# Opening of the first phase: modulation group 0 fetched and applied in two column halves, with the first key and index-query products rearranged around them

A Trainium2 kernel in Tile, reviewed for correctness before it was run.

## The reference

~~~python
import math
import jax, jax.numpy as jnp
from jax import lax
import numpy as np
D_MODEL = 2048
BATCH = 1
SEQ = 512
DEPTH = 1
HEAD_DIM = 64
A_HEADS = 16
A_KV_HEADS = 2
WINDOW = 128
BLOCK = 128
B_HEADS = 16
KV_RANK = 256
IDX_HEADS = 16
IDX_DIM = 64
TOPK_MAX = 256
NUM_BUCKETS = 32
MAX_DISTANCE = 128
D_FF = 5632
CONV_WIDTH = 3
EPS = 1e-6
NEG_INF = -1e30
IDX_SCALE = IDX_DIM ** -0.5 * IDX_HEADS ** -0.5
MIX_WIDTH = (A_HEADS + B_HEADS) * HEAD_DIM
A_Q = A_HEADS * HEAD_DIM
A_KV = A_KV_HEADS * HEAD_DIM
B_Q = B_HEADS * HEAD_DIM
I_Q = IDX_HEADS * IDX_DIM
IN_WIDTH = A_Q + 2 * A_KV + B_Q + KV_RANK + I_Q + IDX_DIM + IDX_HEADS
SPLIT_POINTS = (
    A_Q,
    A_Q + A_KV,
    A_Q + 2 * A_KV,
    A_Q + 2 * A_KV + B_Q,
    A_Q + 2 * A_KV + B_Q + KV_RANK,
    A_Q + 2 * A_KV + B_Q + KV_RANK + I_Q,
    A_Q + 2 * A_KV + B_Q + KV_RANK + I_Q + IDX_DIM,
)
kernel_name = "hymba_swa_dsa_convffn_adaln"
def rms_norm(x, g):
    xf = x.astype(jnp.float32)
    y = xf * lax.rsqrt(jnp.mean(xf * xf, axis=-1, keepdims=True) + EPS)
    return (y * g.astype(jnp.float32)).astype(x.dtype)
def rel_bucket(dist):
    n = jnp.maximum(dist, 0)
    max_exact = NUM_BUCKETS // 2
    nf = jnp.maximum(n, 1).astype(jnp.float32)
    large = max_exact + (jnp.log(nf / max_exact) / math.log(MAX_DISTANCE / max_exact)
                         * (NUM_BUCKETS - max_exact)).astype(jnp.int32)
    large = jnp.minimum(large, NUM_BUCKETS - 1)
    return jnp.where(n < max_exact, n, large)
def swa_attention(q, k, v, sinks, rel_table):
    Bsz, T, H, D = q.shape
    nblk = T // BLOCK
    G = H // A_KV_HEADS
    qb = q.reshape(Bsz, nblk, BLOCK, A_KV_HEADS, G, D)
    pad = ((0, 0), (BLOCK, 0), (0, 0), (0, 0))
    kp = jnp.pad(k, pad).reshape(Bsz, nblk + 1, BLOCK, A_KV_HEADS, D)
    vp = jnp.pad(v, pad).reshape(Bsz, nblk + 1, BLOCK, A_KV_HEADS, D)
    kb = jnp.concatenate([kp[:, :-1], kp[:, 1:]], axis=2)
    vb = jnp.concatenate([vp[:, :-1], vp[:, 1:]], axis=2)
    s = jnp.einsum('bnqkgd,bnskd->bnkgqs', qb, kb).astype(jnp.float32) * (D ** -0.5)
    i = jnp.arange(BLOCK, dtype=jnp.int32)[:, None]
    j = jnp.arange(2 * BLOCK, dtype=jnp.int32)[None, :]
    dist = i + BLOCK - j
    in_window = (dist >= 0) & (dist < WINDOW)
    key_pos = jnp.arange(nblk, dtype=jnp.int32)[:, None, None] * BLOCK - BLOCK + j[None]
    valid = in_window[None] & (key_pos >= 0)
    bias = jnp.transpose(rel_table[rel_bucket(dist)], (2, 0, 1))
    bias = bias.reshape(A_KV_HEADS, G, BLOCK, 2 * BLOCK).astype(jnp.float32)
    s = jnp.where(valid[None, :, None, None], s + bias[None, None], NEG_INF)
    sink = sinks.astype(jnp.float32).reshape(A_KV_HEADS, G)[None, None, :, :, None, None]
    m = jnp.maximum(jnp.max(s, axis=-1, keepdims=True), sink)
    e = jnp.exp(s - m)
    p = e / (jnp.sum(e, axis=-1, keepdims=True) + jnp.exp(sink - m))
    o = jnp.einsum('bnkgqs,bnskd->bnqkgd', p.astype(v.dtype), vb)
    return o.reshape(Bsz, T, H * D)
def dsa_attention(q, c_kv, w_uk, w_uv, q_idx, k_idx, w_idx, rel_table):
    Bsz, T, H, D = q.shape
    nblk = T // BLOCK
    topk = min(TOPK_MAX, T // 4)
    scale = D ** -0.5
    key_pos = jnp.arange(T, dtype=jnp.int32)
    def one_block(blk):
        start = blk * BLOCK
        qpos = start + jnp.arange(BLOCK, dtype=jnp.int32)
        qi = lax.dynamic_slice_in_dim(q_idx, start, BLOCK, axis=1)
        wi = lax.dynamic_slice_in_dim(w_idx, start, BLOCK, axis=1)
        qb = lax.dynamic_slice_in_dim(q, start, BLOCK, axis=1)
        dots = jnp.einsum('bqhd,bsd->bqhs', qi, k_idx).astype(jnp.float32)
        index_score = jnp.einsum('bqh,bqhs->bqs', wi.astype(jnp.float32),
                                 jax.nn.relu(dots)) * IDX_SCALE
        causal = key_pos[None, :] <= qpos[:, None]
        index_score = jnp.where(causal[None], index_score, NEG_INF)
        _, sel = lax.top_k(index_score, topk)
        c_sel = jax.vmap(lambda ck, ix: ck[ix])(c_kv, sel)
        q_lat = jnp.einsum('bqhd,hrd->bqhr', qb, w_uk)
        s = jnp.einsum('bqhr,bqkr->bqhk', q_lat, c_sel).astype(jnp.float32) * scale
        dist = qpos[None, :, None] - sel
        bias = jnp.moveaxis(rel_table[rel_bucket(dist)], -1, 2).astype(jnp.float32)
        s = jnp.where((dist >= 0)[:, :, None, :], s + bias, NEG_INF)
        p = jax.nn.softmax(s, axis=-1).astype(c_sel.dtype)
        o_lat = jnp.einsum('bqhk,bqkr->bqhr', p, c_sel)
        o = jnp.einsum('bqhr,hrd->bqhd', o_lat, w_uv)
        return o.reshape(Bsz, BLOCK, H * D)
    out = lax.map(one_block, jnp.arange(nblk, dtype=jnp.int32))
    return jnp.transpose(out, (1, 0, 2, 3)).reshape(Bsz, T, H * D)
def conv_ffn(h, w_up, conv_w, conv_b, w_down):
    u, g = jnp.split(h @ w_up, 2, axis=-1)
    u = lax.conv_general_dilated(
        u, conv_w[:, None, :], window_strides=(1,), padding=((CONV_WIDTH - 1, 0),),
        dimension_numbers=('NWC', 'WIO', 'NWC'), feature_group_count=D_FF) + conv_b
    return (jax.nn.silu(u) * g) @ w_down
def setup_inputs(seed: int = 0) -> dict:
    key = jax.random.key(seed)
    ks = jax.random.split(key, 20)
    f32 = jnp.float32
    nrm = lambda k, shape, s: jax.random.normal(k, shape, f32) * s
    return {
        "x": nrm(ks[0], (BATCH, SEQ, D_MODEL), 1.0),
        "c": nrm(ks[1], (BATCH, D_MODEL), 1.0),
        "w_mod": nrm(ks[2], (DEPTH, D_MODEL, 6 * D_MODEL), D_MODEL ** -0.5),
        "b_mod": nrm(ks[3], (DEPTH, 6 * D_MODEL), 0.02),
        "norm_attn": 1.0 + nrm(ks[4], (DEPTH, D_MODEL), 0.02),
        "w_in": nrm(ks[5], (DEPTH, D_MODEL, IN_WIDTH), D_MODEL ** -0.5),
        "attn_sinks": nrm(ks[6], (DEPTH, A_HEADS), 0.5),
        "kv_norm": 1.0 + nrm(ks[7], (DEPTH, KV_RANK), 0.02),
        "w_uk": nrm(ks[8], (DEPTH, B_HEADS, KV_RANK, HEAD_DIM), KV_RANK ** -0.5),
        "w_uv": nrm(ks[9], (DEPTH, B_HEADS, KV_RANK, HEAD_DIM), KV_RANK ** -0.5),
        "rel_bias": nrm(ks[10], (NUM_BUCKETS, A_HEADS + B_HEADS), 0.3),
        "w_out": nrm(ks[11], (DEPTH, MIX_WIDTH, D_MODEL), MIX_WIDTH ** -0.5),
        "norm_ffn": 1.0 + nrm(ks[12], (DEPTH, D_MODEL), 0.02),
        "w_up": nrm(ks[13], (DEPTH, D_MODEL, 2 * D_FF), D_MODEL ** -0.5),
        "conv_w": nrm(ks[14], (DEPTH, CONV_WIDTH, D_FF), CONV_WIDTH ** -0.5),
        "conv_b": nrm(ks[15], (DEPTH, D_FF), 0.02),
        "w_down": nrm(ks[16], (DEPTH, D_FF, D_MODEL), D_FF ** -0.5),
        "norm_final": 1.0 + nrm(ks[17], (D_MODEL,), 0.02),
    }
def reference(x, c, w_mod, b_mod, norm_attn, w_in, attn_sinks, kv_norm, w_uk, w_uv,
              rel_bias, w_out, norm_ffn, w_up, conv_w, conv_b, w_down, norm_final):
    Bsz, T, _ = x.shape
    rel_a = rel_bias[:, :A_HEADS]
    rel_b = rel_bias[:, A_HEADS:]
    c_act = jax.nn.silu(c)
    for l in range(DEPTH):
        mod = c_act @ w_mod[l] + b_mod[l]
        sh1, sc1, g1, sh2, sc2, g2 = [m[:, None, :] for m in jnp.split(mod, 6, axis=-1)]
        h = rms_norm(x, norm_attn[l]) * (1.0 + sc1) + sh1
        qa, ka, va, qb, ckv, qi, ki, wi = jnp.split(h @ w_in[l], SPLIT_POINTS, axis=-1)
        qa = qa.reshape(Bsz, T, A_HEADS, HEAD_DIM)
        ka = ka.reshape(Bsz, T, A_KV_HEADS, HEAD_DIM)
        va = va.reshape(Bsz, T, A_KV_HEADS, HEAD_DIM)
        qb = qb.reshape(Bsz, T, B_HEADS, HEAD_DIM)
        ckv = rms_norm(ckv, kv_norm[l])
        qi = qi.reshape(Bsz, T, IDX_HEADS, IDX_DIM)
        out_a = swa_attention(qa, ka, va, attn_sinks[l], rel_a)
        out_b = dsa_attention(qb, ckv, w_uk[l], w_uv[l], qi, ki, wi, rel_b)
        mix = jnp.concatenate([out_a, out_b], axis=-1) @ w_out[l]
        x = x + g1 * mix
        h = rms_norm(x, norm_ffn[l]) * (1.0 + sc2) + sh2
        x = x + g2 * conv_ffn(h, w_up[l], conv_w[l], conv_b[l], w_down[l])
    return rms_norm(x, norm_final)
_drawn_inputs = setup_inputs
def setup_inputs(seed=0):
    import zlib
    import numpy as np
    out = dict(_drawn_inputs(seed))
    spreads = {}
    factors = {'norm_attn': 5.738,
     'attn_sinks': 38.955,
     'kv_norm': 8.0,
     'norm_ffn': 4.123,
     'conv_b': 6.907,
     'norm_final': 8.224}
    for name, (base, spread) in spreads.items():
        noise = np.random.default_rng([zlib.crc32(name.encode()), seed]).standard_normal(out[name].shape)
        drawn = base * np.exp(spread * noise) if base else spread * noise
        out[name] = __import__('jax').numpy.asarray(drawn.astype(out[name].dtype))
    for name, factor in factors.items():
        out[name] = (out[name] * factor).astype(out[name].dtype)
    return out
~~~

## The kernel before

This version passed the check below.

Parts that the change does not touch are left out, as marked.

~~~python
from contextlib import ExitStack, contextmanager
import concourse.bass as bass
import concourse.tile as tile
from concourse import mybir
from concourse.masks import make_identity
from concourse._compat import with_exitstack
F32 = mybir.dt.float32
F32R = mybir.dt.float32r
AF = mybir.ActivationFunctionType
OP = mybir.AluOpType
PSUM = bass.MemoryType.PSUM
DRAM = bass.MemoryType.DRAM
P = 128
T = 512
D = 2048
KT = D // P
NB = T // P
FF = 5632
FT = FF // P
HEADS = 16
NEG = 1e30
EPS = 1e-6
TOPK = 128
KEYW = 4 * P + 80
AHEAD_LOAD = 5
RAW, PAIRS = 5, 3
AHEAD_SPLIT = 3
@with_exitstack
def hybrid_trunk(ctx, tc, xT, cT, wm, bm, nrm, wik, wiq, wi1, sinks, kvn, wuk, wuv, rel, onehot,
# ... lines 30 to 48 left out
    const = ctx.enter_context(tc.tile_pool(name="const", bufs=1))
    ringc = tc.tile_pool(name="ring", bufs=1, side="right")
    ring = ringc.__enter__()
    big = ctx.enter_context(tc.tile_pool(name="big", bufs=1))
# ... lines 53 to 57 left out
    def whole(name):
        return [Pieces([big.tile([P, 4, T], F32R, tag=f"b{'hl'[i]}{j}", name=f"{name}{'hl'[i]}{j}")
                        for j in range(4)]) for i in range(2)]
    h1h, h1l = whole("h1")
    psp = ctx.enter_context(tc.tile_pool(name="psum", bufs=1, space=PSUM))
    banks = {"acc": 2, "sc": 3, "tp": 2, "o": 1}
    sc_turn = [0]
    def bank(tag, name, shape=(P, T)):
# ... lines 66 to 68 left out
        return psp.tile(list(shape), F32, tag=tag, bufs=banks.get(tag, 1), name=name)
# ... lines 70 to 76 left out
    dram = ctx.enter_context(tc.tile_pool(name="scratch", bufs=1, space=DRAM))
    identr = const.tile([P, P], F32R, name="identr")
    ones = const.tile([P, P], F32, name="ones")
# ... lines 80 to 83 left out
    epsc = const.tile([P, 9], F32, name="epsc")[:, 0:1]
    pool.memset(epsc, EPS)
    def load_const(ap, shape, name):
        t = const.tile(shape, F32, name=name)
        pool.dma_start(t, ap)
        return t
    first = {n: (const.tile(shape, F32, name=n), ap) for n, ap, shape in (
# ... lines 91 to 93 left out
    rel_sb = const.tile([33, 32], F32, name="rel_sb")
    pool.memset(rel_sb[32:33], -NEG)
    pool.dma_start(rel_sb[0:32], rel)
    ixc = tc.tile_pool(name="ix", bufs=1)
    ix = ixc.__enter__()
    qi = [ix.tile([P, T], F32, tag=f"m{i}", name=f"qi{i}") for i in range(8)]
    cact = c_sb
    cpad = ix.tile([P, KT, 32], F32, name="cpad")
    pool.memset(cpad, 0.0)
    onepad = const.tile([P, 32], F32, name="onepad")
    pool.memset(onepad, 0.0)
    pool.memset(onepad[:, 0:1], 1.0)
    mod = const.tile([P, 24, 4], F32, name="mod")
    a1 = const.tile([P, KT], F32, name="a1")
    a2 = const.tile([P, KT], F32, name="a2")
    def mcol(v, dt):
        if v < 2:
            return mod[:, dt // 2, 2 * v + dt % 2: 2 * v + dt % 2 + 1]
# ... lines 112 to 116 left out
    nsink = const.tile([P, HEADS], F32, name="nsink")
    mixd = [dram.tile([P, T], F32, name=f"mixd{i}") for i in range(KT)]
    biasd = dram.tile([32, 2, 1024], F32, name="biasd")
# ... lines 120 to 123 left out
    def pair_tile(name):
        return ring.tile([P, 2, 512], F32, tag="two", bufs=PAIRS, name=name)
    def load_raw(src, name):
        t = ring.tile([P, 512], F32, tag="raw", bufs=RAW, name=name)
# ... lines 128 to 130 left out
    def split(raw, lo, n, name):
        hi_t = ring.tile([P, 512], F32R, tag="whi", bufs=4, name=f"{name}h")
        lo_t = ring.tile([P, 512], F32R, tag="wlo", bufs=4, name=f"{name}l")
        act.copy(hi_t[:, :n], raw[:, lo:lo + n])
        low_by[0].tensor_tensor(lo_t[:, :n], raw[:, lo:lo + n], hi_t[:, :n].bitcast(F32), OP.subtract)
        return hi_t, lo_t
    def mm3(ps, wh, wl, ah, al, start, stop):
        pe.matmul(ps, wh, ah, start=start, stop=False)
        pe.matmul(ps, wh, al, start=False, stop=False)
        pe.matmul(ps, wl, ah, start=False, stop=stop)
    def keep_busy(n, name, src):
        ps = bank("o", name)
        for i in range(n):
# ... lines 144 to 146 left out
    def rstd_parts(accs, n, name, get, diag, nb=NB, busy=0):
        ps = get(f"{name}s")
        for b in range(nb):
            for i, a in enumerate(accs):
                pe.matmul(ps[:, b:b + 1], a[:, P * b:P * b + P], ones[:, 0:1],
                          start=i == 0, stop=i == len(accs) - 1)
        if busy:
            keep_busy(busy, f"{name}b", accs[0])
        r = const.tile([P, NB], F32, tag="rms", bufs=1, name=f"{name}r")
        act.activation(r[:, 0:nb], ps[:, 0:nb], AF.Sqrt, bias=epsc, scale=1.0 / n)
        dve.reciprocal(r[:, 0:nb], r[:, 0:nb])
        for b in range(nb):
            dve.tensor_scalar(diag[:, P * b:P * b + P], ident, r[:, b:b + 1], None, OP.mult)
        yield
        out = get(name)
        for b in range(nb):
            pe.matmul(out[:, P * b:P * b + P], ones, diag[:, P * b:P * b + P], start=True, stop=True)
        yield out
    def modulate(hi_t, lo_t, xk, a, b):
        act.activation(hi_t, xk, AF.Identity, bias=b, scale=a)
        act.activation(xk, xk, AF.Identity, bias=b, scale=a)
        dve.tensor_tensor(lo_t, xk, hi_t.bitcast(F32), OP.subtract)
    def split_to(hi_t, lo_t, full, keep=False):
        hi = act.copy(hi_t, full)
        if keep:
            tc.keep_in_program_order(hi)
        dve.tensor_tensor(lo_t, full, hi_t.bitcast(F32), OP.subtract)
    def mod_load(g, q, mp, bufs):
        t = mp.tile([P, 4, 512], F32, tag="mraw", bufs=bufs, name=f"mraw{g}_{q}")
        sp.dma_start(t, wm[g, q])
        return t
    def mod_acc(accs, t, kt):
        acc = accs[kt % len(accs)]
        if kt < len(accs):
            tc.keep_in_program_order(dve.tensor_scalar(acc, t, cact[:, kt:kt + 1], None, OP.mult))
        else:
            tc.keep_in_program_order(dve.scalar_tensor_tensor(acc, t, cact[:, kt:kt + 1], acc, OP.mult, OP.add))
    def mod_rows(ps, t, q, start, stop):
        for k in range(4):
            pe.matmul(ps[32 * k:32 * k + 32], cpad[:, 4 * q + k], t[:, k], start=start, stop=stop)
    def mod_cols(ps, accs):
        for i in range(4):
            for a in accs:
                pe.matmul(ps[:, i:i + 1], a[:, P * i:P * i + P], ones[:, 0:1],
                          start=a is accs[0], stop=a is accs[-1])
    def mod_accs(g, mp, bufs, n=1):
        return [mp.tile([P, 512], F32, tag=f"macc{i}", bufs=1 if i else bufs, name=f"macc{g}_{i}") for i in range(n)]
# ... lines 194 to 198 left out
    def ahead(gen, n):
        while True:
            with later(-n):
                if next(gen, StopIteration) is StopIteration:
                    return
            yield
    def mod_gen(groups, load, depth, mp, get, behind=0, bufs=1):
        pieces = [(g, kt) for g in groups for kt in range(KT)]
        tiles = [load(*x) for x in pieces[:depth - 1]]
        due = []
        def columns(g, acc):
            ps = get(f"mps{g}")
            mod_cols(ps, acc)
            return lambda: tc.keep_in_program_order(
                dve.tensor_tensor(mod[:, g], ps[:, 0:4], bm_sb[:, g], OP.add))
        for i, (g, kt) in enumerate(pieces):
            if due and i > due[0][0]:
                if bufs == 1:
                    yield
                middle.append(columns(*due.pop(0)[1:]))
            if i + depth - 1 < len(pieces):
                tiles.append(load(*pieces[i + depth - 1]))
            if kt == 0:
                acc = mod_accs(g, mp, bufs)
            mod_acc(acc, tiles.pop(0), kt)
            if kt == KT - 1:
                due.append((i + behind, g, acc))
            yield
        for _ in range(behind):
# ... lines 228 to 232 left out
    middle = []
    def start(gen, delay=0, low=False):
        def run():
            for _ in range(delay):
                yield
            yield from gen
        (idle if low else active).append(run())
    paced = []
    def pace(gen, every):
        paced.append([gen, every, pe.cols])
    def run_paced(all_of=False):
        for e in list(paced):
            while all_of or pe.cols >= e[2]:
                e[2] += e[1]
                if next(e[0], StopIteration) is StopIteration:
                    paced.remove(e)
                    break
    def run_middle():
        todo = list(middle)
        middle.clear()
        for f in todo:
            f()
    def step():
        run_middle()
        for group in (active, idle):
            for g in list(group):
                if next(g, StopIteration) is StopIteration:
                    group.remove(g)
        run_paced()
    def finish_all():
        run_paced(True)
        while active or idle or middle:
            step()
    class Raw:
        def __init__(self, src, name):
            self.src, self.name, self.t = src.rearrange("p a b -> p (a b)"), name, {}
        def load(self, part):
            if part not in self.t:
                x, name = self.src[:, 512 * part:512 * part + 512], f"{self.name}_{part}"
                self.t[part] = load_raw(x, name)
    class Slot:
        def __init__(self, raw, part, mm, after=None):
            self.raw, self.part, self.mm, self.after, self.w = raw, part, mm, after, None
        def load(self):
            self.raw.load(self.part)
        def split(self):
            if self.w is None:
                self.load()
                self.w = split(self.raw.t[self.part], 0, 512, f"{self.raw.name}_{self.part}")
    def unit_slots(src, name, ps_of, acts, after):
        raw = Raw(src, f"{name}r")
        box = {}
        def mm(s):
            def f(w, ks=range(4)):
                if "ps" not in box:
                    box["ps"] = ps_of(name)
                ah, al = acts()
                for k in ks:
                    kt = 4 * s + k
                    c = slice(P * k, P * k + P)
                    mm3(box["ps"], w[0][:, c], w[1][:, c], ah[:, kt], al[:, kt], kt == 0, kt == KT - 1)
            return f
        return [Slot(raw, s, mm(s), (lambda: after(box["ps"])) if s == 3 else None) for s in range(4)]
    def drive(slots, lo, hi, halves=False, ahead=AHEAD_LOAD):
        for i in range(lo, hi):
            for j in range(i, min(i + ahead + 1, len(slots))):
                slots[j].load()
            for j in range(i, min(i + min(ahead, AHEAD_SPLIT) + 1, len(slots))):
                slots[j].split()
            if halves:
                slots[i].mm(slots[i].w, range(2))
# ... lines 304 to 309 left out
            if slots[i].after:
                slots[i].after()
    keys = ["ckv0", "ckv1", "ka", "va", "ki"]
    key_ps = {"ki": ki_ps}
    with tc.tile_pool(name="ph0", bufs=1) as p0:
        xn = [p0.tile([P, 4, T], F32, name=f"xn{i}") for i in range(4)]
        ORD = (["c_sb"],["sink_sb"],["bm_sb","nrm_sb"])
        fetched = {}
        def fetch_mod(j, lo=0, hi=4):
            for q in range(lo, hi):
                fetched[j, q] = mod_load(j, q, p0, 4)
        def fetch_keys(j):
            t = p0.tile([P, 2, KEYW], F32, tag="kraw", bufs=2, name=f"wik{j}")
            sp.dma_start(t, wik[j])
            fetched["k", j] = t
        def fetch_qi(j):
            src = wiq[j].rearrange("p a b -> p (a b)")
            for i in range(2):
                fetched["q", j, i] = load_raw(src[:, 512 * i:512 * i + 512], f"wiq{j}_{i}")
            t = pair_tile(f"wiq{j}_2")
            sp.dma_start(t, src[:, 1024:].rearrange("p (a b) -> p a b", a=2))
            for i in range(2):
                fetched["q", j, 2 + i] = t[:, i]
        maccs, mrows, maccs0 = {}, {}, []
        by_pe = [[0,1,2,3],[0,1,2,3]]+[[3],[2,3]]*3
        def fill(n):
            for _ in range(n):
                m = fill.at
                if m == 16 * 8:
                    return
                fill.at += 1
                j, kt = divmod(m, KT)
                q = kt // 4
                if q in by_pe[j]:
                    if kt % 4 == 3:
                        if j not in mrows:
                            mrows[j] = bank("acc", f"mrow{j}")
                        mod_rows(mrows[j], fetched[j, q], q, q == by_pe[j][0], q == by_pe[j][-1])
                    continue
                k = (kt - 4 * sum(i < q for i in by_pe[j]))
                if k == 0:
                    maccs[j] = mod_accs(j, p0, 2, 1 + (j == 0))
                accs = maccs[j]
                if k < len(accs):
                    dve.tensor_scalar(accs[k], fetched[j, q][:, kt % 4], cact[:, kt:kt + 1], None, OP.mult)
                else:
                    acc = accs[k % len(accs)]
                    dve.scalar_tensor_tensor(acc, fetched[j, q][:, kt % 4], cact[:, kt:kt + 1], acc, OP.mult, OP.add)
        fill.at = 0
        cps, kws = {}, {}
        def split0(j):
            raw = fetched["k", j]
            ws = [split(raw[:, k], 0, 512, f"wik{j}_{k}") for k in range(2)]
            view = raw[:, :, 512:]
            wkh = p0.tile([P, 2, 80], F32R, tag="wkh", bufs=2, name=f"wkh{j}")
            wkl = p0.tile([P, 2, 80], F32R, tag="wkl", bufs=2, name=f"wkl{j}")
            split_to(wkh, wkl, view)
            kws[j] = ws, wkh, wkl
        sp.dma_start(xn[0], xT[0])
        for n in ORD[0]:
            sp.dma_start(*first[n])
        sp.dma_start(xn[1], xT[1])
        for n in ORD[1]:
            sp.dma_start(*first[n])
        for i in range(2, 4):
            sp.dma_start(xn[i], xT[i])
        for n in ORD[2]:
            sp.dma_start(*first[n])
        fetch_mod(0)
        fetch_keys(0)
        act.activation(cact, c_sb, AF.Silu)
        act.activation(nsink[:, 0:1], epsc, AF.Sqrt)
        dve.tensor_copy(cpad[:, :, 0], cact)
        split0(0)
        srow = bank("tp", "srow")
        for kt in range(KT):
            xk = xn[kt // 4][:, kt % 4]
            sq = qi[kt % 8]
            if kt % 4 < 3:
                act.activation(sq, xk, AF.Square)
            else:
                dve.tensor_tensor(sq, xk, xk, OP.mult)
            pe.matmul(srow[32 * (kt % 4):32 * (kt % 4) + 32], onepad, sq, start=kt < 4, stop=kt >= 12)
        sums = qi[0]
        act.copy(sums, srow)
        rs = p0.tile([P, T], F32, name="rs1")
        rs_ps = rstd_of([sums], D, "rs1ps", lambda n: bank("tp", n), qi[6])
        for kt in range(2):
            dve.tensor_tensor(xn[0][:, kt], xn[0][:, kt], rs_ps, OP.mult)
        act.copy(rs, rs_ps)
        for i, n in enumerate(keys[:4]):
            key_ps[n] = bank("sc" if i < 3 else "o", n)
        def cols0(j):
            accs = list(maccs.get(j, []))
            if j in mrows:
                if accs:
                    dve.tensor_tensor(accs[0], mrows[j], accs[0], OP.add)
                else:
                    accs = mod_accs(j, p0, 2)
                    act.copy(accs[0], mrows[j])
            cps[j] = bank("acc", f"mps{j}", (P, 4))
            maccs0[:] = accs
            mod_cols(cps[j], accs)
        def post0(j):
            dve.tensor_tensor(mod[:, j], cps[j], bm_sb[:, j], OP.add)
            dve.scalar_tensor_tensor(a1[:, 2 * j:2 * j + 2], mod[:, j, 2:4], 1.0,
                                     nrm_sb[:, 0, 2 * j:2 * j + 2], OP.add, OP.mult)
            for kt in (2 * j, 2 * j + 1):
                xk = xn[kt // 4][:, kt % 4]
                a = a1[:, kt:kt + 1]
                if j:
                    dve.scalar_tensor_tensor(xk, xk, a, rs, OP.mult, OP.mult)
                    a = 1.0
                act.activation(h1h[:, kt], xk, AF.Identity, bias=mcol(0, kt), scale=a)
                act.activation(xk, xk, AF.Identity, bias=mcol(0, kt), scale=a)
        def lo0(j):
            for kt in (2 * j, 2 * j + 1):
                xk = xn[kt // 4][:, kt % 4]
                dve.tensor_tensor(h1l[:, kt], xk, h1h[:, kt].bitcast(F32), OP.subtract)
        def keys0(j, n):
            ws, wkh, wkl = kws[j]
            for k in range(2):
                kt = 2 * j + k
                for i in range(4):
                    c = slice(P * i, P * i + P)
                    mm3(key_ps[keys[i]], ws[k][0][:, c], ws[k][1][:, c], h1h[:, kt], h1l[:, kt],
                        kt == 0, kt == KT - 1)
                fill(n)
                mm3(ki_ps[:80], wkh[:, k], wkl[:, k], h1h[:, kt], h1l[:, kt], kt == 0, kt == KT - 1)
        def qi0(j, todo):
            for i in range(8):
                if i % 2 == 0:
                    w = split(fetched["q", j, i // 2], 0, 512, f"wiq{j}_{i}")
                ps = bank("tp", f"qip{j}_{i}")
                for k in range(2):
                    cc = slice(256 * (i % 2) + P * k, 256 * (i % 2) + P * k + P)
                    mm3(ps, w[0][:, cc], w[1][:, cc], h1h[:, 2 * j + k], h1l[:, 2 * j + k], k == 0, k == 1)
                if j == 0:
                    act.copy(qi[i], ps)
                else:
                    dve.tensor_tensor(qi[i], qi[i], ps, OP.add)
                for f in todo.get(i, ()):
                    f()
        def fetch(j):
            if j < 8:
                fetch_mod(j)
                fetch_keys(j)
                fetch_qi(j)
        fetch_qi(0)
        fetch(1)
        fill(12)
        keep_busy(2, "busy0", fetched[0, 2][:, 3])
        fill(4)
        keep_busy(2, "busy1", fetched[0, 3][:, 3])
        cols0(0)
        post0(0)
        keep_busy(5, "busy2", maccs0[0])
        lo0(0)
        FK, FQ, CO, PO, LO = (4, 2, 4, 4, 5)
        def bias0():
            t = xn[0]
            for i in range(2):
                ps = bank("tp", f"relps{i}", (32, T))
                pe.matmul(ps, rel_sb, t[:33, i], start=True, stop=True)
                act.mul(t[:32, 2 + i], ps, -1.0)
                for k in range(2):
                    pool.dma_start(biasd[:, k, T * i:T * i + T], t[:32, 2 + i])
        BL, B0 = 3, 3
        for j in range(8):
            fetch(j + 2)
            if j == BL:
                pool.dma_start(xn[0][:33, 0:2], onehot.rearrange("p (a b) -> p a b", a=2))
            if j == B0:
                bias0()
            keys0(j, FK)
            todo = {}
            if j < 7:
                for i in range(8):
                    todo[i] = [lambda: fill(min(FQ, 16 * (j + 2) - fill.at))]
                todo[CO].append(lambda: cols0(j + 1))
                todo[PO].append(lambda: post0(j + 1))
                todo[LO].append(lambda: lo0(j + 1))
                todo[LO].append(lambda: split0(j + 1))
            qi0(j, todo)
    dve.tensor_scalar(nsink, sink_sb, -1.0, None, OP.mult)
    p1c = tc.tile_pool(name="ph1", bufs=1, reuse_waits="tile")
    p1 = p1c.__enter__()
    def acc_ps(name):
        return bank("acc", f"{name}ps")
    def sc_ps(name):
        return bank("sc", name)
    def tp_ps(name, shape=(P, 4, P)):
        return bank("tp", name, shape)
    def tmp_t(name, shape=(P, T)):
        return p1.tile(list(shape), F32, tag="tmp", bufs=2, name=name)
    def stack_q(ps, scale, name):
        q = p1.tile([P, 2, T], F32R, tag="q", bufs=2, name=name)
        for h in range(2):
            own, other = slice(64 * h, 64 * h + 64), slice(64 - 64 * h, 128 - 64 * h)
            act.mul(q[own, h], ps[own], scale)
            dve.scalar_tensor_tensor(q[other, h], ps[own], scale, q[own, h].bitcast(F32),
                                     OP.mult, OP.subtract)
        return q
    def score(ps, q, h, b, kh, kl, k0, k1, hide=None):
        qc = slice(P * b, P * b + P)
        pe.matmul(ps, q[:, h, qc], kh[:, k0:k1], start=True, stop=False)
        if hide is not None:
            pe.matmul(ps, identr, hide, start=False, stop=False)
        pe.matmul(ps, q[:, h, qc], kl[:, k0:k1], start=False, stop=True)
    def dup_k(src, row, kh, kl):
        act.copy(kh[0:64], src)
        act.copy(kh[64:128], src)
        o = kh[row:row + 64]
        dve.tensor_tensor(kl[0:64], src, o.bitcast(F32), OP.subtract)
        dve.tensor_tensor(kl[64:128], src, o.bitcast(F32), OP.subtract)
    ETS = 4
    ki = p1.tile([P, 4, T], F32R, tag="k", bufs=1, name="ki")
    wic = p1.tile([P, NB, 16], F32, name="wic")
    isc = [None] + [p1.tile([P, P * (b + 1)], F32, tag=f"isc{b}", name=f"isc{b}") for b in range(1, NB)]
    keep = [None] * NB
    def index_gen():
        q = stack_q(qi[0], 1.0, "qs0")
        yield
        wps = sc_ps("wps")
        for b in range(NB):
            pe.transpose(wps[:, 16 * b:16 * b + 16], wit[:, P * b:P * b + P], ident[0:16, 0:16])
        dve.tensor_copy(wic, wps[:, 0:16 * NB].rearrange("p (a b) -> p a b", a=NB))
        for i in range(8):
            for h in range(2):
                hd = 2 * i + h
                dps = []
                for b in range(1, NB):
                    dp = sc_ps(f"dots{hd}_{b}")
                    score(dp[:, :P * (b + 1)], q, h, b, ki[:, 0], ki[:, 1], 0, P * (b + 1))
                    dps.append(dp)
                if h and i < 7:
                    nxt = stack_q(qi[i + 1], 1.0, f"qs{i + 1}")
                for b in range(1, NB):
                    n = P * (b + 1)
# ... lines 549 to 551 left out
                    if hd == 0:
                        dve.tensor_scalar(isc[b], r[:, :n], w, None, OP.mult)
                    else:
                        dve.scalar_tensor_tensor(isc[b], r[:, :n], w, isc[b], OP.mult, OP.add)
                yield
            if i < 7:
                q = nxt
        start(select_gen(), low=True)
    def select_gen():
        for b in range(1, NB):
            pool.affine_select(isc[b][:, P * b:], isc[b][:, P * b:], pattern=[[-1, P]],
                               compare_op=OP.is_ge, fill=-NEG, base=0, channel_multiplier=1)
        yield
        ops = []
        top, wk, cur = {}, {}, {}
        rounds = TOPK // 8
        for b in range(1, NB):
            top[b] = p1.tile([P, rounds, 8], F32, name=f"top{b}")
            wk[b] = p1.tile([P, P * (b + 1)], F32, tag=f"wk{b}", name=f"wk{b}")
# ... lines 571 to 577 left out
        for r in range(rounds):
            for f in (biggest, drop):
                if f is drop and r == rounds - 1:
                    continue
                for b in range(1, NB):
# ... lines 583 to 586 left out
        for b in range(1, NB):
            thr = top[b][:, rounds - 1, 7:8]
            cnt = p1.tile([P, 1], F32, name=f"cnt{b}")
            gt = tmp_t(f"gt{b}")[:, :P * (b + 1)]
            dve.tensor_scalar(gt, isc[b], thr, None, OP.is_gt, OP.add, accum_out=cnt)
            dve.tensor_scalar(isc[b], isc[b], thr, None, OP.is_equal)
            dve.tensor_scalar(cnt, cnt, -1.0, float(TOPK), OP.mult, OP.add)
            dve.tensor_tensor_scan(wk[b], isc[b], isc[b], 0.0, OP.add, OP.max)
            yield
            dve.scalar_tensor_tensor(isc[b], wk[b], cnt, isc[b], OP.is_le, OP.mult)
            dve.tensor_tensor(isc[b], isc[b], gt, OP.add)
            keep[b] = p1.tile([P, P * (b + 1)], F32R, tag=f"wk{b}", name=f"keep{b}")
            dve.tensor_scalar(keep[b], isc[b], 1.0, -NEG, OP.subtract, OP.mult)
            yield
    ch = p1.tile([P, 2, T], F32R, name="ch")
    cl = p1.tile([P, 2, T], F32R, name="cl")
    va = p1.tile([P, NB, P], F32, name="va")
    ka = p1.tile([P, 4, T], F32R, tag="ka", bufs=1, name="ka")
    wit = tmp_t("wit", (16, T))
    dup_k(ki_ps[0:64], 0, ki[:, 0], ki[:, 1])
    act.mul(wit, ki_ps[64:80], 1.0 / 32.0)
    def keys_gen():
        cf, csq = [], []
        for i in range(2):
            cf.append(p1.tile([P, T], F32, tag="s", bufs=2, name=f"cf{i}", padded_shape=[P, 1280]))
            csq.append(p1.tile([P, T], F32, tag="et", bufs=ETS, name=f"csq{i}"))
            act.activation(csq[i], key_ps[f"ckv{i}"], AF.Square)
            act.copy(cf[i], key_ps[f"ckv{i}"])
        kar = p1.tile([P, T], F32, tag="et", bufs=ETS, name="kar")
        act.copy(kar, key_ps["ka"])
        vat = p1.tile([P, T], F32, tag="et", bufs=ETS, name="vat")
        act.copy(vat, key_ps["va"])
        yield
        krs = p1.tile([P, T], F32, tag="et", bufs=ETS, name="krs")
        act.copy(krs, rstd_of(csq, 256, "kvss", lambda n: tp_ps(n, (P, T)), krs))
        for g in range(2):
            dup_k(kar[64 * g:64 * g + 64], 64 * g, ka[:, 2 * g], ka[:, 2 * g + 1])
        yield
        tps = tp_ps("vatp")
        for b in range(NB):
            pe.transpose(tps[:, b], vat[:, P * b:P * b + P], ident)
        dve.tensor_copy(va, tps)
        for i in range(2):
            dve.scalar_tensor_tensor(cf[i], cf[i], kvn_sb[:, i:i + 1], krs, OP.mult, OP.mult)
            split_to(ch[:, i], cl[:, i], cf[i])
        yield
    turn_s = [0]
    class Head:
        def __init__(self, name, tb_src, q, h, kh, kl, spans, nsk, sink, mask, v_of):
# ... lines 636 to 638 left out
            for b in range(NB):
                o, k0, n = spans[b]
                jobs += [(b, k0 // P + j, o + P * j, j == 0, j == n // P - 1) for j in range(n // P)]
            self.parts = [jobs[g:g + 4] for g in range(0, len(jobs), 4)]
            self.ets = {}
        def third(self):
            if len(self.parts) < 3:
                return False
            turn_s[0] += 1
            return turn_s[0] % 3 == 0
        def load(self):
            self.nt = self.tb_src.shape[-1]
            self.tb = p1.tile([P, T], F32, tag="tb", bufs=2, name=f"tb{self.name}")
            sp.dma_start(self.tb[:, :self.nt], self.tb_src)
        def scores(self):
            name, spans = self.name, self.spans
            if self.third():
                s = p1.tile([P, 1280], F32, tag="ka", name=f"s{name}", padded_shape=[P, 4 * T])
            else:
                s = p1.tile([P, 1280], F32, tag="s", bufs=2, name=f"s{name}")
            self.s = s
            nm = p1.tile([P, NB], F32, tag="nm", bufs=3, name=f"nm{name}")
            den = self.den = p1.tile([P, NB], F32, tag="den", bufs=3, name=f"den{name}")
            banks, used, where = [], [], [None] * NB
            for b in sorted(range(NB), key=lambda b: -spans[b][2]):
# ... lines 664 to 667 left out
                else:
                    i = len(banks)
                    banks.append(sc_ps(f"sc{name}_{i}"))
                    used.append(0)
                where[b] = banks[i][:, used[i]:used[i] + n]
# ... lines 673 to 681 left out
            if self.sink is not None:
                self.es = p1.tile([P, NB], F32, tag="es", bufs=3, name=f"es{name}")
# ... lines 684 to 692 left out
        def turn(self, p):
            part = self.parts[p]
            tp = tp_ps(f"tp{self.name}_{p}")
            et = p1.tile([P, 4, P], F32, tag="et", bufs=ETS, name=f"et{self.name}_{p}")
# ... lines 697 to 737 left out
    def out_box(i):
        box = {}
        def get():
            if "t" not in box:
                box["t"] = bank("o", f"o{i}")
            return box["t"]
        def finish():
            if i < 8:
                mixa[i] = ix.tile([P, T], F32, tag=f"m{i}", name=f"mixa{i}")
# ... lines 747 to 768 left out
    def prep_gen(i):
        wr = p1.tile([P, 2 * P], F32, tag="wuk", bufs=1, name=f"wukr{i}")
# ... lines 771 to 781 left out
        k = p1.tile([P, 4, T], F32R, tag="k", bufs=1, name=f"kb{i}")
# ... lines 783 to 791 left out
        v = p1.tile([P, NB, 2 * P], F32, tag="v", bufs=2, name=f"vb{i}")
# ... lines 793 to 827 left out
    def squares(dt, name):
        xk = env["x2"][dt // 4][:, dt % 4]
        if dt == 0:
            env["sacc"] = env["px"].tile([P, T], F32, tag="sacc", bufs=1, name=f"{name}acc")
            act.activation(env["sacc"], xk, AF.Square)
        else:
            sq = env["px"].tile([P, T], F32, tag="mt", bufs=4, name=f"{name}{dt}")
            act.activation(sq, xk, AF.Square)
            dve.tensor_tensor(env["sacc"], env["sacc"], sq, OP.add)
    def norm_rows(name):
        rs = env["px"].tile([P, T], F32, tag="rs", bufs=1, name=name)
# ... lines 839 to 861 left out
    x2d = [dram.tile([P, 4, T], F32, name=f"x2d{i}") for i in range(4)]
    actd = [dram.tile([P, 4, T], F32, name=f"actd{i}") for i in range(FT // 4)]
    total = [[dram.tile([P, 2, T], F32, name=f"total{h}_{dq}") for dq in range(4)] for h in range(2)]
    W = T // 2
    BLK = 8 * W
    ORDER = (1, 2, 6, 5, 7, 3, 4)
    NP = 3
    GROUPS = FT // 8
    form = {}
    cut_turn = [2]
    def cut(x, name, keep=False):
        w = env["px0"].tile([P, 2, 1024], F32R, tag=f"x2_{cut_turn[0] % 4}", name=f"w{name}")
        cut_turn[0] += 1
        split_to(w[:, 0], w[:, 1], x, keep)
        return w[:, 0], w[:, 1]
    def conv(f, y, u, keep=False):
        a = act.activation(y, u, AF.Identity, bias=cb_sb[:, f:f + 1], scale=cw_sb[:, f, 2:3])
        if keep:
# ... lines 880 to 899 left out
    def fr_tile(tag, name):
        return env["fr"].tile([P, 1024], F32, tag=tag, name=name)
# ... lines 902 to 908 left out
    def duo_load(f, tag):
# ... lines 910 to 913 left out
        else:
            t = env["raw2"].tile([P, 1024], F32, tag=tag, name=f"r{tag}{f}")
# ... lines 916 to 955 left out
    class Duo:
# ... lines 957 to 959 left out
        def load(self):
            pass
        def split(self):
            if self.late:
                self.late = False
# ... lines 965 to 984 left out
        def out(self):
            f, box, i = self.f, self.box, ORDER[self.pos]
            ut = env["ut"]
            if i == 1:
                box["u"] = ut.tile([P, 2, T], F32, tag="u", bufs=2, name=f"ut{f}")
# ... lines 990 to 994 left out
            elif i == 5:
                box["g"] = ut.tile([P, 3, W], F32, tag="g", bufs=2, name=f"gt{f}")
# ... lines 997 to 1005 left out
            else:
# ... lines 1007 to 1011 left out
                y = ut.tile([P, T], F32, tag="y", bufs=2, name=f"y{f}")
# ... lines 1013 to 1017 left out
    def t_forms():
# ... lines 1019 to 1022 left out
        for i in (6, 7, 4):
            t = made[i] = tt.tile([P, 2, 8, W], F32R, tag=f"t{i}", name=f"t{i}_up")
# ... lines 1025 to 1038 left out
    def place(tag, name, shape=(P, 2, 1024), dt=F32):
        return big.tile(list(shape), dt, tag=f"b{tag}", name=name)
# ... lines 1041 to 1060 left out
    def act_form(g, pos):
        p11, p21, p12, p22 = [stage(g, k, c) for k in range(2) for c in range(2)]
        spare = down_t["spare"].rearrange("p (a b) -> p a b", a=4) if pos > 1 else None
        if pos in (0, 2, 4):
            t = env["tt"].tile([P, 4, 4, W], F32R, tag=("t6", "t7", "t4")[pos // 2], name=f"af{g}_{pos}")
# ... lines 1066 to 1120 left out
    DORDER = (1, 5, 6, 3, 7, 2, 4)
# ... lines 1122 to 1132 left out
    class Down:
# ... lines 1134 to 1137 left out
        def load(self):
            pass
        def split(self):
            if self.w is None:
                g, odd = divmod(self.n, 2)
# ... lines 1143 to 1147 left out
        def mm(self, w):
            box, i, n = self.box, DORDER[self.pos], self.n
            new = i in (1, 2, 5)
            if new and self.p == 0:
                tags = {1: ("acc", "acc") if n % 2 == 0 else ("tp", "tp")}.get(i, ("sc0", "sc1"))
                box["x" if i == 1 else "y"] = [psp.tile([P, T], F32, tag=t, bufs=banks.get(t, 1), name=f"p{n}_{i}_{b}")
# ... lines 1154 to 1178 left out
    LAST = (0, 2, 1, 3)
# ... lines 1180 to 1214 left out
    class Kept:
        def __init__(self, n, mm, after=None):
            self.n, self.mm, self.after, self.w = n, mm, after, None
        def load(self):
            for m in range(self.n // 2, min(self.n // 2 + 2, 8)):
                kept_load(m)
        def split(self):
            if self.w is None:
                n = self.n
# ... lines 1224 to 1231 left out
    def last_acts():
        t = env["tt"].tile([P, 2, 4, T], F32R, tag="t7", name="lasta")
# ... lines 1234 to 1326 left out
    def raw_mod(g, kt):
        t = env["ut"].tile([P, 512], F32, tag="mr", bufs=2, name=f"mraw{g}_{kt}")
# ... lines 1329 to 1363 left out
    frc = tc.tile_pool(name="fr", bufs=1, reuse_waits="tile")
    env["fr"] = ctx.enter_context(frc)
    env["px0"] = ctx.enter_context(tc.tile_pool(name="px0", bufs=1, reuse_waits="tile"))
    pxc = tc.tile_pool(name="ph3", bufs=1, side="right", reuse_waits="tile")
    env["px"] = px = pxc.__enter__()
    env["x2"] = [env["px0"].tile([P, 4, T], F32, tag=f"x2_{i}", name=f"x2_{i}") for i in range(4)]
    sp.dma_start(env["x2"][0], xT[0])
    def px_mod(g, kt):
        t = px.tile([P, 512], F32, tag="mraw", bufs=8, name=f"mraw{g}_{kt}")
# ... lines 1373 to 1388 left out
    env["fq"] = [big.tile([P, 2, 2, 2, W], F32R, tag=f"b{'hl'[q % 2]}{q // 2}", name=f"h2_{q}") for q in range(8)]
# ... lines 1390 to 1398 left out
    env["tt"] = ctx.enter_context(tc.tile_pool(name="tt", bufs=1, reuse_waits="tile"))
# ... lines 1400 to 1407 left out
    rawc = tc.tile_pool(name="raw2", bufs=1, side="right", reuse_waits="tile")
# ... lines 1409 to 1411 left out
    utc = tc.tile_pool(name="ut", bufs=1, side="right", reuse_waits="tile")
# ... lines 1413 to 1416 left out
    def stage0(k, c):
        t = env["raw2"].tile([P, 1024], F32, tag="abed"[2 * k + c], name=f"stage0_{k}{c}")
# ... lines 1419 to 1448 left out
    evc = ctx.enter_context(tc.tile_pool(name="ev", bufs=1, side="right", reuse_waits="tile"))
    down_t["e"] += [evc.tile([P, 1024], F32, name=f"ev{j}") for j in range(2, 4)]
    pxr = ctx.enter_context(tc.tile_pool(name="ph5f", bufs=1, side="right", reuse_waits="tile"))
    down_t["a2"] = pxr.tile([P, 2, 1024], F32, tag="x2b_3", name="rawa2")
# ... lines 1453 to 1456 left out
    for j, i in enumerate(LAST):
        drive(slots, at, at + 28)
        at += 28
        x2b[i] = pxr.tile([P, 4, T], F32, tag=f"x2b_{i}", name=f"x2b_{i}")
# ... lines 1461 to 1464 left out
    t = env["tt"].tile([P, 4, 2, T], F32, tag="t6", name="ct")
# ... lines 1466 to 1471 left out
    t = env["tail"] = env["tt"].tile([P, 8, T], F32, tag="t4", name="tail")
# ... lines 1473 to 1485 left out
def kernel(x, c, w_mod, b_mod, norm_attn, w_in, attn_sinks, kv_norm, w_uk, w_uv, rel_bias, w_out,
# ... lines 1487 to 1542 left out
    for name, a in arrays.items():
        a = np.ascontiguousarray(a)
        feeds[f"in_{name}_dram"] = a
        args.append(nc.dram_tensor(f"in_{name}_dram", a.shape, _mybir.dt.from_np(a.dtype), kind="ExternalInput").ap())
    args.append(nc.dram_tensor("out_0_dram", (4, P, 4, T), F32, kind="ExternalOutput").ap())
# ... lines 1548 to 1553 left out
~~~

## The change

The change shortens the wait before the first useful matmul. The weights of modulation group 0 arrive as two half-width fetches, one per 128-row tile of the normalised input, and TensorE computes each half's shift and scale separately. Key and index-query products for tile 0 then start while the second half is still arriving. Two index-query sums stay open in PSUM until tile 1 is ready, and the remaining groups keep the existing paced `fill` schedule.

~~~diff
--- before.py
+++ after.py
@@ -321,18 +321,30 @@
         def fetch_keys(j):
             t = p0.tile([P, 2, KEYW], F32, tag="kraw", bufs=2, name=f"wik{j}")
             sp.dma_start(t, wik[j])
             fetched["k", j] = t
-        def fetch_qi(j):
+        half_tiles = []
+        def fetch_half(h):
+            for q in range(4):
+                if h == 0:
+                    t = p0.tile([P, 4, 512], F32, tag="mraw", bufs=4, name=f"mraw0_{q}")
+                    half_tiles.append(t.rearrange("p a b -> p (a b)"))
+                t = half_tiles[q][:, 1024 * h:1024 * h + 1024]
+                x = wm[0, q].rearrange("p a b -> p (a b)").rearrange("p (s h c) -> p h s c", h=2, c=P)
+                sp.dma_start(t.rearrange("p (s c) -> p s c", c=P), x[:, h])
+        def fetch_qi(j, parts=(0, 1, 2)):
             src = wiq[j].rearrange("p a b -> p (a b)")
             for i in range(2):
-                fetched["q", j, i] = load_raw(src[:, 512 * i:512 * i + 512], f"wiq{j}_{i}")
+                if i in parts:
+                    fetched["q", j, i] = load_raw(src[:, 512 * i:512 * i + 512], f"wiq{j}_{i}")
+            if 2 not in parts:
+                return
             t = pair_tile(f"wiq{j}_2")
             sp.dma_start(t, src[:, 1024:].rearrange("p (a b) -> p a b", a=2))
             for i in range(2):
                 fetched["q", j, 2 + i] = t[:, i]
         maccs, mrows, maccs0 = {}, {}, []
-        by_pe = [[0,1,2,3],[0,1,2,3]]+[[3],[2,3]]*3
+        by_pe = [[], [0, 1, 2, 3]] + [[3], [2, 3]] * 3
         def fill(n):
             for _ in range(n):
                 m = fill.at
                 if m == 16 * 8:
@@ -347,16 +359,16 @@
                         mod_rows(mrows[j], fetched[j, q], q, q == by_pe[j][0], q == by_pe[j][-1])
                     continue
                 k = (kt - 4 * sum(i < q for i in by_pe[j]))
                 if k == 0:
-                    maccs[j] = mod_accs(j, p0, 2, 1 + (j == 0))
+                    maccs[j] = mod_accs(j, p0, 2)
                 accs = maccs[j]
                 if k < len(accs):
                     dve.tensor_scalar(accs[k], fetched[j, q][:, kt % 4], cact[:, kt:kt + 1], None, OP.mult)
                 else:
                     acc = accs[k % len(accs)]
                     dve.scalar_tensor_tensor(acc, fetched[j, q][:, kt % 4], cact[:, kt:kt + 1], acc, OP.mult, OP.add)
-        fill.at = 0
+        fill.at = 16
         cps, kws = {}, {}
         def split0(j):
             raw = fetched["k", j]
             ws = [split(raw[:, k], 0, 512, f"wik{j}_{k}") for k in range(2)]
@@ -374,10 +386,13 @@
         for i in range(2, 4):
             sp.dma_start(xn[i], xT[i])
         for n in ORD[2]:
             sp.dma_start(*first[n])
-        fetch_mod(0)
+        fetch_half(0)
         fetch_keys(0)
+        fetch_qi(0, (0,))
+        fetch_half(1)
+        fetch_qi(0, (1, 2))
         act.activation(cact, c_sb, AF.Silu)
         act.activation(nsink[:, 0:1], epsc, AF.Sqrt)
         dve.tensor_copy(cpad[:, :, 0], cact)
         split0(0)
@@ -416,56 +431,101 @@
                                      nrm_sb[:, 0, 2 * j:2 * j + 2], OP.add, OP.mult)
             for kt in (2 * j, 2 * j + 1):
                 xk = xn[kt // 4][:, kt % 4]
                 a = a1[:, kt:kt + 1]
-                if j:
-                    dve.scalar_tensor_tensor(xk, xk, a, rs, OP.mult, OP.mult)
-                    a = 1.0
-                act.activation(h1h[:, kt], xk, AF.Identity, bias=mcol(0, kt), scale=a)
-                act.activation(xk, xk, AF.Identity, bias=mcol(0, kt), scale=a)
+                dve.scalar_tensor_tensor(xk, xk, a, rs, OP.mult, OP.mult)
+                act.activation(h1h[:, kt], xk, AF.Identity, bias=mcol(0, kt), scale=1.0)
+                act.activation(xk, xk, AF.Identity, bias=mcol(0, kt), scale=1.0)
         def lo0(j):
             for kt in (2 * j, 2 * j + 1):
                 xk = xn[kt // 4][:, kt % 4]
                 dve.tensor_tensor(h1l[:, kt], xk, h1h[:, kt].bitcast(F32), OP.subtract)
-        def keys0(j, n):
+        acc0 = mod_accs(0, p0, 2)[0]
+        half_row = {}
+        def rows0(h, q):
+            if h not in half_row:
+                half_row[h] = bank("acc", f"mrow0_{h}")
+            for k in range(4):
+                c = 1024 * h + 256 * k
+                pe.matmul(half_row[h][32 * k:32 * k + 32, :256], cpad[:, 4 * q + k], half_tiles[q][:, c:c + 256],
+                          start=q == 0, stop=q == 3)
+        def half0(h):
+            acc = acc0[:, 256 * h:256 * h + 256]
+            act.copy(acc, half_row[h][:, :256])
+            ps = bank("acc", f"mps0_{h}", (P, 4))
+            for i in range(2):
+                pe.matmul(ps[:, i:i + 1], acc[:, P * i:P * i + P], ones[:, 0:1], start=True, stop=True)
+            keep_busy(4, f"busy2_{h}", acc)
+            dve.tensor_tensor(mod[:, 0, h::2], ps[:, 0:2], bm_sb[:, 0, h::2], OP.add)
+            a, b = a1[:, h:h + 1], mcol(0, h)
+            dve.scalar_tensor_tensor(a, mod[:, 0, 2 + h:3 + h], 1.0, nrm_sb[:, 0, h:h + 1], OP.add, OP.mult)
+            act.activation(h1h[:, h], xn[0][:, h], AF.Identity, bias=b, scale=a)
+            full = qi[4 + h]
+            dve.tensor_scalar(full, xn[0][:, h], a, b, OP.mult, OP.add)
+            dve.tensor_tensor(h1l[:, h], full, h1h[:, h].bitcast(F32), OP.subtract)
+        def key_products(j, k, n=0):
             ws, wkh, wkl = kws[j]
-            for k in range(2):
-                kt = 2 * j + k
-                for i in range(4):
-                    c = slice(P * i, P * i + P)
-                    mm3(key_ps[keys[i]], ws[k][0][:, c], ws[k][1][:, c], h1h[:, kt], h1l[:, kt],
-                        kt == 0, kt == KT - 1)
-                fill(n)
-                mm3(ki_ps[:80], wkh[:, k], wkl[:, k], h1h[:, kt], h1l[:, kt], kt == 0, kt == KT - 1)
+            kt = 2 * j + k
+            for i in range(4):
+                c = slice(P * i, P * i + P)
+                mm3(key_ps[keys[i]], ws[k][0][:, c], ws[k][1][:, c], h1h[:, kt], h1l[:, kt],
+                    kt == 0, kt == KT - 1)
+            fill(n)
+            mm3(ki_ps[:80], wkh[:, k], wkl[:, k], h1h[:, kt], h1l[:, kt], kt == 0, kt == KT - 1)
+        qi_w = {}
+        def qi_products(j, i, ks, ps=None, stop=True):
+            if (j, i // 2) not in qi_w:
+                qi_w[j, i // 2] = split(fetched["q", j, i // 2], 0, 512, f"wiq{j}_{i}")
+            w = qi_w[j, i // 2]
+            start = ps is None
+            if start:
+                ps = bank("tp", f"qip{j}_{i}")
+            for k in ks:
+                cc = slice(256 * (i % 2) + P * k, 256 * (i % 2) + P * k + P)
+                mm3(ps, w[0][:, cc], w[1][:, cc], h1h[:, 2 * j + k], h1l[:, 2 * j + k],
+                    start and k == ks[0], stop and k == ks[-1])
+            return ps
         def qi0(j, todo):
             for i in range(8):
-                if i % 2 == 0:
-                    w = split(fetched["q", j, i // 2], 0, 512, f"wiq{j}_{i}")
-                ps = bank("tp", f"qip{j}_{i}")
-                for k in range(2):
-                    cc = slice(256 * (i % 2) + P * k, 256 * (i % 2) + P * k + P)
-                    mm3(ps, w[0][:, cc], w[1][:, cc], h1h[:, 2 * j + k], h1l[:, 2 * j + k], k == 0, k == 1)
+                ps = qi_products(j, i, (0, 1))
                 if j == 0:
                     act.copy(qi[i], ps)
                 else:
                     dve.tensor_tensor(qi[i], qi[i], ps, OP.add)
                 for f in todo.get(i, ()):
                     f()
+        def first0(n, todo):
+            key_products(0, 0)
+            for i in range(2):
+                act.copy(qi[i], qi_products(0, i, (0,)))
+            rows0(1, 0)
+            rows0(1, 1)
+            held = [qi_products(0, i, (0,), stop=False) for i in (2, 3)]
+            rows0(1, 2)
+            rows0(1, 3)
+            half0(1)
+            key_products(0, 1, n)
+            order = [2, 3, 0, 1, 4, 5, 6, 7]
+            for at, i in enumerate(order):
+                if i < 2:
+                    dve.tensor_tensor(qi[i], qi[i], qi_products(0, i, (1,)), OP.add)
+                elif i < 4:
+                    act.copy(qi[i], qi_products(0, i, (1,), held[i - 2]))
+                else:
+                    act.copy(qi[i], qi_products(0, i, (0, 1)))
+                for f in todo.get(at, ()):
+                    f()
         def fetch(j):
             if j < 8:
                 fetch_mod(j)
                 fetch_keys(j)
                 fetch_qi(j)
-        fetch_qi(0)
         fetch(1)
-        fill(12)
-        keep_busy(2, "busy0", fetched[0, 2][:, 3])
-        fill(4)
-        keep_busy(2, "busy1", fetched[0, 3][:, 3])
-        cols0(0)
-        post0(0)
-        keep_busy(5, "busy2", maccs0[0])
-        lo0(0)
+        for q in range(4):
+            rows0(0, q)
+            if q > 1:
+                keep_busy(2, f"busy{q}", half_tiles[q])
+        half0(0)
         FK, FQ, CO, PO, LO = (4, 2, 4, 4, 5)
         def bias0():
             t = xn[0]
             for i in range(2):
@@ -480,18 +540,23 @@
             if j == BL:
                 pool.dma_start(xn[0][:33, 0:2], onehot.rearrange("p (a b) -> p a b", a=2))
             if j == B0:
                 bias0()
-            keys0(j, FK)
+            if j:
+                for k in range(2):
+                    key_products(j, k, FK)
             todo = {}
             if j < 7:
                 for i in range(8):
                     todo[i] = [lambda: fill(min(FQ, 16 * (j + 2) - fill.at))]
                 todo[CO].append(lambda: cols0(j + 1))
                 todo[PO].append(lambda: post0(j + 1))
                 todo[LO].append(lambda: lo0(j + 1))
                 todo[LO].append(lambda: split0(j + 1))
-            qi0(j, todo)
+            if j:
+                qi0(j, todo)
+            else:
+                first0(FK, todo)
     dve.tensor_scalar(nsink, sink_sb, -1.0, None, OP.mult)
     p1c = tc.tile_pool(name="ph1", bufs=1, reuse_waits="tile")
     p1 = p1c.__enter__()
     def acc_ps(name):
~~~

## The check

The check is the build for the chip, then a run in the instruction-level simulator with its race detector on. The run must end, and the outputs must be finite and agree with the reference within bounds. The ways it can end:

A. it passes
B. a data race: two accesses to the same memory (SBUF, PSUM or DRAM) that nothing orders, a PSUM bank conflict among them
C. a semaphore race: a wait that different increments can meet, or an increment or clear that is not ordered with a wait and can change what the wait sees
D. deadlock or hang: instructions wait on each other for ever, whether the build finds the cycle, the simulator stops, or the run times out
E. NaN or inf turns up in an output or on the way
F. wrong values: finite, but they differ from the reference by more than the check allows
G. a read of memory that was never written or still holds another tile's data, or an access out of bounds
H. the build refuses the kernel: no space, an operand or instruction that the hardware rules do not allow, or a check of the builder such as low-precision accumulation
I. the chip stops the program with an error

## The review, before the run

**Half layout: safe.** A row of `wm[0, q]` is (k, v, h, c). The view `"p (s h c) -> p h s c"` makes s = 2k+v. The destination offset is therefore 1024h + 256k + 128v + c, which is what `rows0` reads with `c = 1024 * h + 256 * k`. `half0` writes `mod[:, 0, h::2]`, columns h and h+2, which match `mcol(0, h)` and `mod[:, 0, 2 + h:3 + h]`.

**PSUM in `rows0`: safe.** Each k writes its own 32-partition quadrant and starts only at q == 0. The two columns of `mps0_h` are single matmuls that both start and stop.

**Held sums: safe.** `held` occupies both `tp` banks, and nothing between asks for `tp`. The later calls pass `ps`, so `start` is false and k=1 accumulates. For `qi[0]` and `qi[1]`, a copy of k=0 is followed by an add of k=1.

**Split slots: safe.** `whi` and `wlo` have four each. wik0_0, wik0_1 and two query splits fill them, and the next split comes after `key_products(0, 1, n)`.

**`mraw`: safe.** Group 1's loads wait for `rows0(1, q)`, whose own DMAs are queued earlier on SP.

**Scratch `qi[4 + h]`: safe.** Its earlier readers are the square sums, and its final copy comes later. The two roundings in `full` are harmless.

**Bank `o`: doubtful.** `key_ps["va"]` takes the only `o` slot at its first write in `key_products(0, 0)` and keeps it until `act.copy(vat, key_ps["va"])`. `half0(1)` then calls `keep_busy(4, f"busy2_{h}", acc)`, which wants `o`. Those filler matmuls must wait until phase 1.
- Nothing reads their result. They only keep `acc0` alive, and the later groups can cycle through the other `macc0` slot.
- By a rough layout, `vat` does not lie over `acc0`, so no cycle appears. If the omitted body of `keep_busy` pins program order, this becomes a deadlock at build.
- That body must also accept sources 256 and 2048 columns wide.

**Fill count: least trustworthy.** `cols0(1)` needs all 16 steps of group 1, so `fill.at` must be 32. `by_pe[1]` is `[0, 1, 2, 3]`, so `mod_rows` for q runs only at `kt % 4 == 3`, that is at m = 19, 23, 27 and 31.

- Before: `fill.at` was 16 on entering the loop. `keys0(0, FK)` called `fill(4)` twice, giving 24. Four calls of `fill(2)` at i = 0..3 gave 32. `cols0(1)` at `CO` = 4 saw a full sum.
- After: `fill.at = 16`. `key_products(0, 0)` uses the default `n=0`, and `key_products(0, 1, n)` adds 4, giving 20. The fills at positions 0 to 4 give 22, 24, 26, 28 and 30.
- At position 4 the list is fill, `cols0(1)`, `post0(1)`. Only m ≤ 29 has run, so q=3 is missing when `act.copy(accs[0], mrows[j])` reads the bank.
- Position 5 then issues q=3 into `mrows[1]`, after the copy. Tile sees a legal write after read and keeps that order, so the contribution is lost.

All four quadrants were written by q=0..2, so on a chip the read is finite and defined. The Trainium skill's PSUM page says hardware allows a synchronised read of a partial sum in the middle of a group, so no race or fault is expected on a chip.

The size is not marginal. `mod[:, 1]` lacks 512 of 2048 terms. With silu of a normal near 0.6 rms, shift and scale for rows 256–511 are off by about 0.3. `norm_attn` near 5.7 multiplies the scale error. That changes `h` in an eighth of its rows, and with it every projection and the top-k choice.

For j ≥ 1, two `fill(4)` calls and four `fill(2)` calls still reach 16 steps before `cols0(j + 1)`. Only group 1 is short.

Chances: A 4%, B 2%, C 1%, D 15%, E 1%, F 67%, G 3%, H 6%, I 1%.

Forecast: F

## The result

The version deadlocked.

~~~text
DeadlockException: Deadlock detected!
Tile busy2_1_379 (needed by I-380, InstMatmult from kernel.py::44) is waiting for a slot of tag 'o' of pool 'psum' (bufs=1); all of that tag's slots are held by va_246.
Tile mraw8_6_3798 (needed by I-3799, InstDMACopy from kernel.py::1390) is waiting for a slot of tag 'two' of pool 'ring' (bufs=3); all of that tag's slots are held by mraw8_0_3771, mraw8_2_3773, mraw8_4_3775.
Tile qa1ps_1919 (needed by I-1920, InstMatmult from kernel.py::44) is waiting for a slot of tag 'acc' of pool 'psum' (bufs=2); all of that tag's slots are held by ki_ps_137, qa0ps_1716.
Tile qa2r_0h_1961 (needed by I-1963, InstTensorCopy from kernel.py::134) is waiting for a slot of tag 'whi' of pool 'ring' (bufs=4); all of that tag's slots are held by qa1r_0h_1748, qa1r_1h_1821, qa1r_2h_1874, qa1r_3h_1915.
Tile qa3r_1_2135 (needed by I-2136, InstDMACopy from kernel.py::128) is waiting for a slot of tag 'raw' of pool 'ring' (bufs=5); all of that tag's slots are held by qa2r_0_1872, qa2r_1_1913, qa2r_2_1959, qa2r_3_2018, qa3r_0_2088.
If the tiles on a line above must be live at the same time, raise bufs= for their tag or give some of them another tag.
  line 1613, in kernel: with _tile.TileContext(nc) as tc:
~~~

## The repair

A later version passed the same check. Against the failing version:

~~~diff
--- before.py
+++ after.py
@@ -448,19 +448,20 @@
                 c = 1024 * h + 256 * k
                 pe.matmul(half_row[h][32 * k:32 * k + 32, :256], cpad[:, 4 * q + k], half_tiles[q][:, c:c + 256],
                           start=q == 0, stop=q == 3)
         def half0(h):
             acc = acc0[:, 256 * h:256 * h + 256]
             act.copy(acc, half_row[h][:, :256])
             ps = bank("acc", f"mps0_{h}", (P, 4))
             for i in range(2):
                 pe.matmul(ps[:, i:i + 1], acc[:, P * i:P * i + P], ones[:, 0:1], start=True, stop=True)
-            keep_busy(4, f"busy2_{h}", acc)
+            if h == 0:
+                keep_busy(4, "busy2", acc)
             dve.tensor_tensor(mod[:, 0, h::2], ps[:, 0:2], bm_sb[:, 0, h::2], OP.add)
             a, b = a1[:, h:h + 1], mcol(0, h)
             dve.scalar_tensor_tensor(a, mod[:, 0, 2 + h:3 + h], 1.0, nrm_sb[:, 0, h:h + 1], OP.add, OP.mult)
             act.activation(h1h[:, h], xn[0][:, h], AF.Identity, bias=b, scale=a)
             full = qi[4 + h]
             dve.tensor_scalar(full, xn[0][:, h], a, b, OP.mult, OP.add)
             dve.tensor_tensor(h1l[:, h], full, h1h[:, h].bitcast(F32), OP.subtract)
         def key_products(j, k, n=0):
             ws, wkh, wkl = kws[j]
@@ -549,19 +550,19 @@
                 for i in range(8):
                     todo[i] = [lambda: fill(min(FQ, 16 * (j + 2) - fill.at))]
                 todo[CO].append(lambda: cols0(j + 1))
                 todo[PO].append(lambda: post0(j + 1))
                 todo[LO].append(lambda: lo0(j + 1))
                 todo[LO].append(lambda: split0(j + 1))
             if j:
                 qi0(j, todo)
             else:
-                first0(FK, todo)
+                first0(2 * FK, todo)
     dve.tensor_scalar(nsink, sink_sb, -1.0, None, OP.mult)
     p1c = tc.tile_pool(name="ph1", bufs=1, reuse_waits="tile")
     p1 = p1c.__enter__()
     def acc_ps(name):
         return bank("acc", f"{name}ps")
     def sc_ps(name):
         return bank("sc", name)
     def tp_ps(name, shape=(P, 4, P)):
         return bank("tp", name, shape)
~~~

## Which parts matter

Each of these was run through the same check:

- only the part of the repair at lines 558 to 558 (from `first0(FK, todo)`) of the failing version: deadlocked, as before

## Why

**Holder.** The line `key_ps[n] = bank("sc" if i < 3 else "o", n)` gives `va` the tag `o`, and `banks` allows that tag one slot. A tile takes its slot at its first write. For `va` that is `key_products(0, 0)`, the first call in `first0`, on trip j = 0. It gives the slot up only after its last reader, `act.copy(vat, key_ps["va"])` in `keys_gen`, in phase 1.

**Waiter.** `half0(1)` comes later in `first0`. It calls `keep_busy(4, f"busy2_{h}", acc)`, whose first line is `ps = bank("o", name)`. So `busy2_1` needs the slot after `va` has claimed it. This is the first tile line of the message: `busy2_1_379` waits, and `va_246` holds. In the passing version, and for `half0(0)` here, the filler ran before the first key product, while the slot was free.

**Why the wait never ends.** A wait for phase 1 is not yet a cycle.
- The other lines show that work went on past I-380. `qa0ps` holds an `acc` slot, and tiles of one tag are first written in code order. So every `mps` and `mrow` tile of phase 0 was written earlier, and all of them have since given up their slots.
- All four `whi` slots are held by `qa1r` tiles, so the key weights' high parts of all eight trips were released. Each of those is read by a product into `va`, so all those products were issued.
- What `va` still lacks is its copy into `vat`. `ki_ps` is also still held, and its readers write the phase 1 tiles `ki` and `wit`.

The likely closing edge is memory. `acc0` belongs to `p0` and is handed to the filler as its source, so it stays live until `busy2_1` runs. Pool `ph1` opens right after `p0` closes, so its tiles can reuse that storage. The chain would then be: `busy2_1` waits for `va`, `va` for a copy into a `ph1` tile, that tile for storage of `p0`, and that storage for `busy2_1`.

The message names no `ph1` tile, so the evidence does not settle which one lies over `acc0`. The `acc`, `whi`, `raw` and `two` lines fit work backed up behind this.

**The repair.** The lines `if h == 0:` and `keep_busy(4, "busy2", acc)` remove the deadlock. No filler now asks for `o` in phase 0 after `va` has claimed it. `keep_busy` returns nothing used here, so this is a cure that costs only some filler work.

The line `first0(2 * FK, todo)` does not touch the deadlock: alone, it deadlocked as before. It mends a second fault. `fill.at` starts at 16. With FK, trip 0 reaches 20 after the key products and 30 when `cols0(1)` runs, and 32 are needed. With 2 * FK it reaches 24 and then 32 after position 3. Without it the build could succeed and on a chip `mod[:, 1]` would miss the last quarter of its terms, since all of group 1 goes through `mod_rows`. The guard on the filler alone was not run, so wrong values from this shortage are arithmetic from the code and not a result.

## On a chip

The deadlock does no harm on a chip, because the build stops and there is no program to load; this rests on the tool message. The short `fill` count would do harm if such a version were built, as finite but wrong shift and scale for group 1; this rests on the code and was not run.

## The review in hindsight

The review named the right pair and then let it go. It saw that `va` holds the only `o` slot, that `busy2_1` must wait for phase 1, and that the filler keeps `acc0` alive.

The step that failed is "By a rough layout, `vat` does not lie over `acc0`, so no cycle appears." The review gives no offsets, and it considers only `vat`. The copy into `vat` is not the only phase 1 write that matters. `csq` and `kar` come before `vat` in tag `et`, and tiles of one tag are first written in code order.

What the code showed without any layout is that a `p0` tile was tied to a wait that ends only in `ph1`, the pool opened straight after `p0` closes. That wait had to be proved harmless, and a rough guess does not prove it.

The other route it named, pinned program order in `keep_busy`, is not supported by the message, since later matmuls were scheduled.

The `fill` arithmetic it called least trustworthy is correct, and the repair corrects exactly that count. It is a second fault that a build failure hides, so D with 15% should have stood ahead of F.

## What to carry to other kernels

When a call that takes a PSUM slot is moved later, list which tile of that tag has had its first write by then and where that tile's last reader stands, fillers with unread results included. If the last reader writes into a pool opened after the current one closes, look at every tile the waiting instruction reads: one that belongs to the closing pool can close a cycle. Count paced work again whenever a call in the schedule loses its share, but ask first whether the build can finish at all.
